# A change to a kernel

A Trainium2 kernel in raw Bass. Each change is traced through the code before it is run; then its result is given, and at the end why.

## The inputs

From the reference program:

~~~python
D_MODEL = 1024
BATCH = 1
SEQ = 256
DEPTH = 2
GRID_W = 64
CTX_LEN = 256
N_MIXERS = 3
MIX_CONV = 0
MIX_ATTN = 1
MIX_MLSTM = 2
NORM_EPS = 1e-6
FFN_HIDDEN = 2816
CONV_WIDTH = 3
ATTN_HEAD_DIM = 128
ATTN_Q_HEADS = D_MODEL // ATTN_HEAD_DIM
ATTN_KV_HEADS = 2
ATTN_GROUP = ATTN_Q_HEADS // ATTN_KV_HEADS
ATTN_Q_DIM = ATTN_Q_HEADS * ATTN_HEAD_DIM
ATTN_KV_DIM = ATTN_KV_HEADS * ATTN_HEAD_DIM
ATTN_QKV_DIM = ATTN_Q_DIM + 2 * ATTN_KV_DIM
Q_BLOCK = 128
ROPE_THETA = 10000.0
MLSTM_HEADS = 4
MLSTM_DV = D_MODEL // MLSTM_HEADS
MLSTM_DK = MLSTM_DV // 2
MLSTM_CHUNK = 64
MLSTM_KD = MLSTM_HEADS * MLSTM_DK
MLSTM_N_GATES = 4 * MLSTM_HEADS
MLSTM_KVG_DIM = MLSTM_KD + D_MODEL + MLSTM_N_GATES
MLSTM_IN_DIM = MLSTM_KVG_DIM + MLSTM_KD + D_MODEL
N_MEM = 256
D_MIX = D_MODEL
SB_HEADS = 8
SB_HEAD_DIM = (D_MIX // 2) // SB_HEADS
SB_WIDTH = SB_HEADS * SB_HEAD_DIM
SB_BLOCK = 128
RET_HEADS = 4
RET_HEAD_DIM = (D_MIX // 2) // RET_HEADS
RET_WIDTH = RET_HEADS * RET_HEAD_DIM
def setup_inputs(seed=0):
    out = dict(first_inputs(seed))
    for name, value in second_inputs(seed + 1).items():
        if name != "x":
            out[name + "_2"] = value
    return out
def setup_inputs(seed=0):
    import zlib
    import numpy as np
    out = dict(_drawn_inputs(seed))
    spreads = {}
    factors = {'attn_q_g': 6.551,
     'attn_k_g': 6.704,
     'mix_norm_2': 3.548,
     'sb_norm_2': 4.801,
     'ret_norm_2': 5.603,
     'xa_norm_2': 8.0,
     'mem_norm_2': 7.642,
     'peer_norm_2': 8.139,
     'final_norm_2': 32.161}
    for name, (base, spread) in spreads.items():
        noise = np.random.default_rng([zlib.crc32(name.encode()), seed]).standard_normal(out[name].shape)
        drawn = base * np.exp(spread * noise) if base else spread * noise
        out[name] = jnp.asarray(drawn.astype(out[name].dtype))
    for name, factor in factors.items():
        out[name] = (out[name] * factor).astype(out[name].dtype)
    return out
~~~

## The kernel

This version passes the check below. Parts that the changes do not touch are left out, as marked.

~~~python
from contextlib import ExitStack, contextmanager
import numpy as np
P = 128
D = 1024
KD = D // P
TOK = 256
F = 2816
KF = F // P
SLOTS = 4
MOD_UNITS = 144
MOD_TILE = [3, 0, 4, 5, 1, 6, 2, 7]
MOD_BY_PE, MOD_BY_DVE = (1, 4, 6), (0, 2, 3, 5, 7)
EARLY = 2 * KD
LATE_PAIRS = (MOD_UNITS - EARLY) // 2
JUNK = 5
# ... lines 16 to 27 left out
PH, PK, NK = 8, 16, 128
SPAN = 384
CTX, LAT = slice(0, TOK), slice(TOK, 2 * TOK)
ROUTING, SPREAD, TRIP = NK // 4, 4, 12
GROUPS = TOK // SPREAD
TRIPS, TRIP_GROUPS = (NK - ROUTING) // TRIP, TRIP * 2 // 3
SPREAD_BEHIND = (1, 2, 3, 4, 6, 7, 8, 9)
# ... lines 35 to 56 left out
class Tally:
    def __init__(self, name):
        self.name, self.n, self.loops = name, 0, []
    def at(self, n):
        value = n
        for reg, per in self.loops:
            value = reg * per + value
        return value
    def next(self, k=1):
        self.n += k
        return self.at(self.n)
    def value(self, ahead=0):
        return self.at(self.n + ahead)
@contextmanager
def repeat(eng, trips, tallies, per):
    start = {t.name: t.n for t in tallies}
    with eng.Fori(0, trips) as i:
        for t in tallies:
            if per.get(t.name):
                t.loops.append((i, per[t.name]))
        yield i
        went = {t.name: t.n - start[t.name] for t in tallies if t.n != start[t.name]}
        wanted = {name: per.get(name) for name in went}
        assert went == wanted, (went, wanted)
    for t in tallies:
        if per.get(t.name):
            t.loops.pop()
            t.n = start[t.name] + trips * per[t.name]
def two_blocks(nc, io):
# ... lines 86 to 90 left out
    with ctx:
# ... lines 92 to 115 left out
        room = (nc.sbuf_usable_end - region) // 4
        class Area:
            def __init__(self, start, cols):
                self.at, self.end = start, start + cols
            def take(self, name, cols, dt=f32, **dims):
                start, self.at = self.at, self.at + cols
                assert self.at <= self.end, (name, self.at - self.end)
                tile = nc.alloc_sbuf_tensor_at(name, [P, cols], dt, offset=region + 4 * start)[:, :]
                if dims:
                    (k, n), = dims.items()
                    tile = tile.rearrange(f"p ({k} t) -> p {k} t", **{k: n})
                return tile
        HOT, H2, ACTS, AHEAD = 7 * SPREAD * P, KD * TOK, 8 * TOK, 8
        hot_area = Area(0, HOT)
        h2_area = Area(HOT + AHEAD, 2 * H2)
# ... lines 131 to 137 stand in the diff
        acts_in = acts_area.take("acts_in", 4 * TOK, b=4)
        late_raw = h2_area.take("late_raw", 4 * UNIT)
        h2_area = Area(HOT + AHEAD, 2 * H2)
        area = arena()
        x1 = area.take("x1", KD * 512, k=KD)
# ... lines 143 to 146 left out
        up_at = area.at - arena_at
# ... lines 148 to 157 left out
        h3_hi = arena(2 * KD * 512 + AHEAD).take("h3_hi", KD * TOK, f32r, k=KD)
        h3_lo = arena(3 * KD * 512 + AHEAD).take("h3_lo", KD * TOK, f32r, k=KD)
        up3_hi = arena(up_at + AHEAD).take("up3_hi", HALF * TOK, f32r, k=HALF)
        up3_lo = arena(up_at + HALF * 512 + AHEAD).take("up3_lo", HALF * TOK, f32r, k=HALF)
# ... lines 162 to 165 left out
        mod_junk = area.take("mod_junk", JUNK * UNIT)
# ... lines 167 to 170 left out
        area.at += AHEAD
# ... lines 172 to 178 left out
        area.at += AHEAD
        mixed_hi = area.take("mixed_hi", KD * TOK, f32r, k=KD)
        mixed_lo = area.take("mixed_lo", KD * TOK, f32r, k=KD)
        area.at += 2 * 512 - AHEAD
        base = area.at - arena_at
# ... lines 184 to 189 left out
        z_at = area.at - arena_at
# ... lines 191 to 199 left out
        mem_hi = Area(acts_at, ACTS).take("mem_hi", KD * TOK, f32r, k=KD)
        mem_lo = Area(0, HOT).take("mem_lo", KD * TOK, f32r, k=KD)
# ... lines 202 to 205 left out
        area.at += AHEAD
# ... lines 207 to 220 left out
        area.at += 2 * TOK
        choice = area.take("choice", 3 * TOK, a=3)
        weight_of = arena().take("weight_of", NK * TOK, j=NK)
        y_rows = arena(4096).take("y_rows", 2 * D, s=2)
        rows_out = arena(2048).take("rows_out", 2 * D, s=2)
# ... lines 226 to 233 stand in the diff
        hot_gated = hot_area_rows.take("hot_gated", 4 * SPREAD * P, f32r)\
            .rearrange("p (b q a n) -> p b q a n", b=2, a=2, q=SPREAD)
        weighed = hot_area.take("weighed", 2 * TOK, b=2)
        weighed_hi = hot_area.take("weighed_hi", 2 * TOK, f32r, b=2)
        weighed_lo = hot_area.take("weighed_lo", 2 * TOK, f32r, b=2)
        cond_rows = Area(0, HOT).take("cond_rows", 2 * D, s=2)
        cond_row = Area(acts_at, ACTS).take("cond_row", 2 * D)[0:1, :]
# ... lines 241 to 243 left out
        probs = hot[:, 0:1024].rearrange("p (b n) -> p b n", b=2)
        probs_t = hot[:, 1024:2048].rearrange("p (b n) -> p b n", b=2)
        with_sin = hot[:, 2048:3072].rearrange("p (b g t) -> p b g t", b=2, g=2)
        turn_q = hot[:, 3072:3072 + P]
        inverse_tile = hot[:, 3072:3072 + TOK]
        inverse_cos, inverse_sin = hot[:, 2048:2048 + TOK], hot[:, 2048 + TOK:2048 + 2 * TOK]
        swapped = hot[:, 2560:2560 + 2 * TOK].rearrange("p (b t) -> p b t", b=2)
        q_heads = qk[:, 0:4, :].rearrange("p c (g t) -> p (c g) t", g=2)
        q_squares = qk_squares[:, 0:4, :].rearrange("p c (g t) -> p (c g) t", g=2)
        def const(name):
            c = CONSTS.index(name) * P
            return consts[:, c:c + P]
        def mix_const(name):
            c = MIX_CONSTS.index(name) * P
            return tables_m[:, c:c + P]
        after = P * len(MIX_CONSTS)
# ... lines 260 to 264 left out
        ps = [ps_pairs[n // 2][:, n % 2 * 512:(n % 2 + 1) * 512] for n in range(8)]
        sum_row = late_junk[0:1, 0:512]
        def in_pairs(columns):
            return columns.rearrange("p (a t) -> p t a", a=2)
        def pairs_of(bank):
            return bank.rearrange("p (t a) -> p t a", a=2)
        def by_halves(tile):
            return tile.rearrange("p (a t) -> p a t", a=2)
        def unpaired(bank):
            return bank.rearrange("p (t a) -> p a t", a=2)
# ... lines 275 to 295 left out
        unit_used = sem("unit_used")
        for name in [
            "mod_used_pe",
            "mod_used_dve",
            "late_full0", "late_full1",
            "late_used",
# ... lines 302 to 316 left out
            "evacuated",
            "head_summed", "head_rooted", "head_inverted", "head_scaled", "head_normed", "head_turned", "head_ready",
            "score_ready", "max_ready", "exp_ready", "prob_ready", "flipped", "flip_copied", "pv_ready", "o_copied",
            "z_ready", "z_copied", "soft_ready", "stick_in", "stick_summed", "stick_arg", "stick_exp", "broken", "broken_o",
            "ret_scored", "ret_decayed", "ret_o",
            "mixed_ready", "mean_ready", "centred",
# ... lines 323 to 329 stand in the diff
            sem(name)
        S = sems
        def tallies():
            return {n: Tally(n) for n in S}
        block = ctx.enter_context(nc.Block())
        @block.sync
        def _(sp):
            unit = Tally("unit_used")
            def issue(src, cols=UNIT):
                n = unit.n
                if n >= SLOTS:
                    sp.wait_ge(S["low_ready"], unit.value(1 - SLOTS))
                sp.dma_start(raw[:, n % SLOTS * UNIT:n % SLOTS * UNIT + cols], src).then_inc(raw_full[n % SLOTS], 16)
                unit.next()
            def stream(src, count, first=0):
# ... lines 345 to 349 left out
                if trips:
                    with repeat(sp, trips, [unit], {"unit_used": 8}) as i:
# ... lines 352 to 355 left out
            def stream_down(src, half):
                with repeat(sp, KD // 4, [unit], {"unit_used": 8}) as i:
# ... lines 358 to 370 left out
            by_pe, by_dve = Tally("mod_used_pe"), Tally("mod_used_dve")
            by_dve.n = JUNK + len(MOD_BY_DVE)
            for s in range(8):
                if s in MOD_BY_PE:
                    sp.wait_ge(S["mod_used_pe"], by_pe.next())
                else:
                    sp.wait_ge(S["mod_used_dve"], by_dve.next())
# ... lines 378 to 393 left out
            spilled, weighted = [Tally("spilled0"), Tally("spilled1")], Tally("weighted")
            for layer in range(LAYERS):
# ... lines 396 to 405 left out
                def acts_load(pair, slot, stored=1):
                    if stored:
                        sp.wait_ge(S[f"spilled{slot}"], spilled[slot].next(16 * stored))
# ... lines 409 to 413 left out
                sp.wait_ge(S["weighted"], weighted.next(2))
                acts_load(2, 0, 0)
                with repeat(sp, NK // 4 - 2, [unit, *spilled], {"unit_used": 4, "spilled0": 16, "spilled1": 16}) as i:
# ... lines 417 to 420 left out
                sp.wait_ge(S["weighted"], weighted.next(NK - 6))
                weighted.next(4)
                acts_load(PAIRS - 1, 1, 0)
            assert unit.n == UNITS
# ... lines 425 to 433 left out
        def _(pool):
            T = tallies()
            all_t = list(T.values())
# ... lines 437 to 446 left out
            for layer in range(LAYERS):
                pool.wait_ge(S["low_ready"], T["high_ready"].value())
# ... lines 449 to 458 left out
        def _(pe):
            T = tallies()
            all_t = list(T.values())
            unit = T["unit_used"]
            def take():
                slot = unit.n % SLOTS
                pe.wait_ge(S["low_ready"], unit.next())
                return [part[:, slot * UNIT:(slot + 1) * UNIT] for part in (high, low)]
# ... lines 467 to 498 left out
            def wait(name, k=1):
                pe.wait_ge(S[name], T[name].next(k))
# ... lines 501 to 503 left out
            def norm_sums(sq, cols, gathered=True, alone=True):
                def add(k):
# ... lines 506 to 572 left out
            def down_tiles(cols):
                def hidden_tile(k):
                    if k in (0, HALF - 1):
                        pe.wait_ge(S["product_ready"], T["product_ready"].value(2 - (k == 0)))
# ... lines 577 to 599 left out
            def out_tiles(rhs, n, ready=None, gained=False, begun=None):
                for o in range(KD):
# ... lines 602 to 605 left out
                    if gained and o >= 2:
                        pe.wait_ge(S["split"], T["split"].value(o - 1))
# ... lines 608 to 625 left out
            def to_sbuf(n, rhs, t, fresh=False, rows=0, between=None, ready=None, woven=False):
                if T["evacuated"].n:
                    pe.wait_ge(S["evacuated"], T["evacuated"].value(-rows))
# ... lines 629 to 641 left out
            def rows_to_sbuf(lhs, cols, token_tiles, between=None, bank=0):
                if T["evacuated"].n and bank == 0:
                    pe.wait_ge(S["evacuated"], T["evacuated"].value())
# ... lines 645 to 729 left out
            for k in range(KD):
                if k < 2:
                    pe.wait_ge(S["product_ready"], T["product_ready"].value(1 + k))
# ... lines 733 to 806 left out
            def layer_sums():
                wait("gathered")
                pe.wait_ge(S["squared"], T["squared"].value())
# ... lines 810 to 814 left out
            for layer in range(LAYERS):
# ... lines 816 to 831 left out
                pe.wait_ge(S["evacuated"], T["evacuated"].value())
                kept = T["evacuated"].n
# ... lines 834 to 837 left out
                def keys_kept(c):
                    pe.wait_ge(S["evacuated"], T["evacuated"].at(kept + c + 1))
# ... lines 840 to 927 left out
                pe.wait_ge(S["evacuated"], T["evacuated"].value(-2))
# ... lines 929 to 940 left out
                pe.wait_ge(S["evacuated"], T["evacuated"].value())
# ... lines 942 to 947 left out
                pe.wait_ge(S["evacuated"], T["evacuated"].value())
# ... lines 949 to 970 left out
                    mm.then_inc(unit_used, 1)
                    if u == 0:
                        norm_scale(whole, alone=False)
                T["evacuated"].next(24)
                T["split"].next(16)
# ... lines 976 to 981 stand in the diff
                    for q in range(SPREAD):
                        out = pairs_of(ps[2 + g % 2 * 2 + q // 2][:, q % 2 * TOK:(q % 2 + 1) * TOK])
                        mm = pe.matmul(out, hot_rows[:, 1 + g % 2, q, :], hot_gated[:, g % 2, q].rearrange("p a n -> p n a"),
                                       start=True, stop=True)
                    mm.then_inc(S["spread"], 1)
                with repeat(pe, ROUTING // 4, all_t, {"unit_used": 4, "gelu_done": 4}):
                    for e in range(4):
                        hidden(e)
                wait("choice_ready")
                for a in (2, 0, 1):
# ... lines 992 to 1001 stand in the diff
                    wait("weighted")
                    w = take()
                    for s in range(2):
                        for half in range(2):
                            mm = paired3(ps[4 + 2 * s + half][:, :],
                                         [part[:, b, s * P:(s + 1) * P] for part in (weighed_hi, weighed_lo)],
                                         [part[:, half * 512:(half + 1) * 512] for part in w], first, last,
                                         skip_group_check=True)
                            if last and (layer == LAYERS - 1 or (s, half) == (0, 1)):
                                mm.then_inc(S["rows_done"], 1)
# ... lines 1012 to 1015 left out
                with repeat(pe, NK // 4 - 2, all_t, {"unit_used": 4, "weighted": 4}):
# ... lines 1017 to 1019 left out
                if layer == LAYERS - 1:
                    for s in range(2):
                        for k in range(KD):
                            pe.matmul(ps[4 + 2 * s + k // 4][:, k % 4 * P:(k % 4 + 1) * P], x2[:, k, s * P:(s + 1) * P], ident,
                                      start=False, stop=False, skip_group_check=True)
# ... lines 1025 to 1031 left out
                wait("rows_copied", 2)
                for k in range(KD):
                    flip_rows(0, k)
                wait("rows_copied")
                for k in range(KD):
                    if k == KD // 2:
                        wait("row_copied")
                    mm = flip_rows(1, k)
                    if k % 2:
                        mm.then_inc(S["rows_flipped"], 1)
# ... lines 1042 to 1044 left out
        def _(act):
            T = tallies()
            all_t = list(T.values())
            def wait(name, k=1):
                act.wait_ge(S[name], T[name].next(k))
            def refill():
                n = T["unit_used"].n - 1
                slot, value = n % SLOTS, 16 * (n // SLOTS + 2)
                for reg, per in T["unit_used"].loops:
                    assert per % SLOTS == 0
                    value = reg * (per // SLOTS * 16) + value
                act.wait_ge(raw_full[slot], value)
                act.activation(high[:, slot * UNIT:(slot + 1) * UNIT], raw[:, slot * UNIT:(slot + 1) * UNIT], ACT.Copy)\
                    .then_inc(S["high_ready"], 1)
            def used(k=1):
                for n in range(k):
                    wait("unit_used")
# ... lines 1062 to 1067 stand in the diff
            def squares(x, sq, cols, first=None):
                for k in range(KD):
                    square(x, sq, k, cols, first)
            def residual_squares(x, sq, cols, units, table=True, gained=None):
                if table:
                    act.preload_act_table_set("sqrt_and_others")
                for o in range(KD):
# ... lines 1075 to 1077 left out
                    act.wait_ge(S["residual_added"], T["residual_added"].value(2))
                    if gained:
                        hi, gain_at = gained
                        act.activation(hi[:, o, :], x[:, o, :], ACT.Copy, scale=gain_at(o))                            .then_inc(S["normed"], 1)
# ... lines 1082 to 1095 left out
            def high_of(hi, whole, used_behind):
                for k in range(KD):
                    wait("scaled")
                    act.activation(hi[:, k, :], whole(k), ACT.Copy).then_inc(S["normed"], 1)
                    used(used_behind.get(k, 0))
            def down_units(n):
                with repeat(act, n // 8, all_t, {"unit_used": 8}):
                    used(8)
            def late_load(slot, pair):
                act.wait_ge(S["late_used"], T["late_used"].value(1))
                act.dma_start(late_raw[:, slot * 2 * UNIT:(slot + 1) * 2 * UNIT], io["mod_late"][pair])\
                    .then_inc(S[f"late_full{slot}"], 16)
            def activate_tiles(n, func, t, late=None, last=False):
                def tile(f, pair):
                    wait("unit_used")
                    wait("product_ready")
                    act.activation(by_halves(act_out[:, f % 2, 0:t]), unpaired(ps[f % 2][:, 0:t]), func).then_inc(S["activated"], 1)
                    if pair is not None:
                        late_load((late + f + 1) % 2, pair + 1)
                        T["late_used"].next(4)
                    refill()
                    used()
                is_late = late is not None
                with repeat(act, n // 4, all_t, {"unit_used": 8, "product_ready": 4, "late_used": 16 * is_late}) as i:
# ... lines 1120 to 1123 left out
            def to_sbuf(outs, func=ACT.Copy, first=0):
                for u, out in enumerate(outs, first):
                    wait("unit_used")
                    act.activation(by_halves(out), unpaired(ps[u % 4][:, 0:out.shape[-1]]), func).then_inc(S["evacuated"], 1)
                    refill()
            def rows_to_sbuf(outs, units, bank=0):
                used(units)
                for s, out in enumerate(outs):
                    act.activation(out, ps[bank + s][:, 0:out.shape[-1]], ACT.Copy).then_inc(S["evacuated"], 1)
            def softmax_heads(items, scale, keys, out, n_out, ahead=None):
                def flip(n):
                    wait("flipped")
                    act.activation(probs_t[:, n % 2, 0:keys], ps[2 + n % 2][:, 0:keys], ACT.Copy)\
                        .then_inc(S["flip_copied"], 1)
                def result(n):
                    wait("pv_ready")
                    act.activation(out(*items[n]), ps[4 + n % 2][:, 0:n_out * P].rearrange("p (o t) -> p o t", o=n_out),
                                   ACT.Copy).then_inc(S["o_copied"], 1)
# ... lines 1142 to 1163 left out
            both = slice(0, 512)
# ... lines 1165 to 1167 left out
            act.activation(sum_row, ps[7][0:1, :], ACT.Copy).then_inc(S["row_kept"], 1)
            for s in range(SLOTS):
                act.wait_ge(raw_full[s], 16)
                act.activation(high[:, s * UNIT:(s + 1) * UNIT], raw[:, s * UNIT:(s + 1) * UNIT], ACT.Copy)\
# ... lines 1172 to 1198 left out
            def heads_to_sbuf(parts, first):
                for u, (out, squared) in enumerate(parts):
# ... lines 1201 to 1203 left out
                    act.activation(by_halves(squared), bank, ACT.Square).then_inc(S["evacuated"], 1)
# ... lines 1205 to 1216 left out
            def values():
                used(1)
                for s in range(4):
                    act.activation(av[:, s, :], ps[2 + s][:, 0:KVH * HD], ACT.Copy).then_inc(S["evacuated"], 1)
# ... lines 1221 to 1227 left out
            for layer in range(LAYERS):
# ... lines 1229 to 1243 left out
                gates_kept = T["evacuated"].value()
                for hd in range(SBH):
                    wait("z_ready")
                    act.activation(z[:, hd * SPAN:(hd + 1) * SPAN], ps[hd % 4][:, 0:SPAN], ACT.Copy, scale=SBD ** -0.5)\
                        .then_inc(S["z_copied"], 1)
                for half in range(2):
                    wait("z_copied", 4)
                    part = slice(half * 4 * SPAN, (half + 1) * 4 * SPAN)
# ... lines 1252 to 1256 left out
                def memory_keys(c, bank):
                    wait("unit_used")
                    act.activation(by_halves(x_k[:, c, :]), unpaired(ps[bank][:, 0:TOK]), ACT.Copy).then_inc(S["evacuated"], 1)
                    refill()
                def memory_values(half, banks):
                    used(4)
                    for s, n in enumerate(banks):
                        act.activation(x_v[:, s, half * 512:(half + 1) * 512], ps[n][:, :], ACT.Copy)\
# ... lines 1265 to 1281 left out
                for c in range(2):
                    act.activation(heads_o[:, 2 * c:2 * c + 2, :], ps[4 + c][:, :].rearrange("p (c t) -> p c t", c=2),
                                   ACT.Copy)
                wait("ret_o")
                for c in range(2):
                    mm = act.activation(r_qk[:, 2 * c:2 * c + 2, :], ps[6 + c][:, :].rearrange("p (c t) -> p c t", c=2),
                                        ACT.Copy)
# ... lines 1289 to 1307 left out
                residual_squares(x2, squares2, whole, 1, table=False, gained=(h2_hi, layer_gain(16)))
# ... lines 1309 to 1313 left out
                def last_queries():
                    wait("unit_used")
                    act.activation(by_halves(x_q[:, KD - 1, :]), unpaired(ps[(KD - 1) % 4][:, 0:TOK]), ACT.Copy)\
                        .then_inc(S["evacuated"], 1)
                    refill()
# ... lines 1319 to 1322 left out
                def tile_high(k):
                    wait("scaled")
                    act.activation(h2_hi[:, k, :], scaled_tile_of(k), ACT.Copy)\
                        .then_inc(S["tile_high"], 1)
                for u in range(4):
                    for c in query_tiles(u):
                        wait("unit_used")
                        act.activation(by_halves(p_q_hi[:, c, :]), unpaired(ps[c % 4][:, 0:TOK]), ACT.Copy)\
                            .then_inc(S["evacuated"], 1)
                        refill()
# ... lines 1333 to 1339 left out
                    for s in range(2):
                        act.activation(scores[:, s, 4 * u:4 * u + 4, :],
                                       ps[key_bank(u) + s][:, :].rearrange("p (c k) -> p c k", c=4), ACT.Copy,
                                       scale=key_scale[:, s:s + 1])\
                            .then_inc(S["evacuated"], 1)
                    refill()
                T["evacuated"].next(24)
                def held(j, refilled=True):
                    wait("unit_used")
                    if refilled and j % 2 == 0:
                        wait(f"spilled{j // 2 % 2}", 16)
                    act.activation(by_halves(acts_out[:, j % 4, :]), unpaired(ps[j % 2][:, 0:TOK]), ACT.Gelu)\
# ... lines 1352 to 1357 stand in the diff
                wait("x2_stored", 16)
                for j in range(4):
                    held(j, False)
                    if j % 2:
                        spill(j, j // 2)
                with repeat(act, ROUTING // 4 - 3, all_t, {"unit_used": 4, "gelu_done": 4, "spilled0": 16, "spilled1": 16}) as i:
                    for j in range(4):
                        held(j)
                        if j % 2:
                            spill(j, i * 2 + (2 + j // 2))
                wait("best_ready")
                act.activation(ps[7][:, 0:TOK], choice[:, 2, :], ACT.Exp).then_inc(S["gate_exp"], 1)
                for j in range(ROUTING - 8, ROUTING):
                    held(j)
                    if j % 2:
                        spill(j, j // 2)
                for a, out in ((2, gates_of), (0, picked[:, 1, :]), (1, picked[:, 0, :])):
                    wait("choice_flipped")
                    act.activation(out, ps[4 + a][:, 0:TOK], ACT.Copy).then_inc(S["picked_ready"], 1)
                def keep_spread(g, first):
                    wait("spread")
# ... lines 1379 to 1392 stand in the diff
                    used(4)
                act.dma_start(x2, x2_dram).then_inc(S["x2_back"], 16)
                if layer == LAYERS - 1:
                    act.dma_start(gain_rows, io["final_rows"]).then_inc(S["gain_loaded"], 16)
                act.preload_act_table_set("sqrt_and_others")
# ... lines 1398 to 1401 left out
                wait("rows_done")
                for half in range(2):
                    act.activation(y_rows[:, 0, half * 512:(half + 1) * 512], ps[4 + half][:, :], ACT.Copy)\
                        .then_inc(S["rows_copied"], 1)
                wait("unit_used")
                act.activation(y_rows[:, 1, 0:512], ps[6][:, :], ACT.Copy).then_inc(S["rows_copied"], 1)
                refill()
                for b in range(4):
                    T["residual_added"].next()
                    act.wait_ge(S["residual_added"], T["residual_added"].value(2))
                    for k in (2 * b, 2 * b + 1):
                        act.activation(h2_hi[:, k, :], x2[:, k, :], ACT.Copy,
# ... lines 1414 to 1422 left out
            for n in range(4):
                wait("rows_done")
# ... lines 1425 to 1429 left out
            for s in range(2):
                act.wait_ge(S["row_gained"], 2 * s + 1)
                wait("row_inverted")
                act.activation(rows_out[:, s, 0:512], y_rows[:, s, 0:512], ACT.Copy, scale=row_inverse[:, s:s + 1])\
                    .then_inc(S["left_ready"], 1)
        @block.vector
        def _(dve):
            T = tallies()
            all_t = list(T.values())
            def wait(name, k=1):
                dve.wait_ge(S[name], T[name].next(k))
# ... lines 1441 to 1443 left out
            def settle():
                dve.wait_ge(S["dve_step"], T["dve_step"].value())
# ... lines 1446 to 1467 left out
            def gather(sq, k, cols, part=None):
                wait("squared")
                if 1 <= k < KD - 1:
# ... lines 1471 to 1473 left out
                    mark(dve.tensor_tensor(new, old, sq[:, k, cols], ALU.add))
# ... lines 1475 to 1479 left out
            def low_parts(units):
                for _ in range(units):
                    slot = T["high_ready"].n % SLOTS
                    col = slice(slot * UNIT, (slot + 1) * UNIT)
                    wait("high_ready")
                    lower(low[:, col], raw[:, col], high[:, col]).then_inc(S["low_ready"], 1)
            def product_tiles(n, t, split=True, late=None):
# ... lines 1487 to 1491 left out
                def products(f, j):
                    wait("unit_used", 2)
                    wait("activated")
                    a, b = by_halves(act_out[:, f % 2, 0:t]), unpaired(ps[2 + f % 2][:, 0:t])
                    if not split:
                        dve.tensor_tensor(by_halves(conv_in[:, j, :]), a, b, ALU.mult).then_inc(S["product_ready"], 1)
# ... lines 1498 to 1511 left out
            def add_tile(o, j, layer, sub, streams, x=x1, banks=ps[4:6]):
                for n, (c, stream) in enumerate(streams):
                    col = ((layer * 9 + sub * 3 + 2) * KD) * 2 + stream
                    out, old = x1[:, j, c] if x is x1 else x[:, j, :], x1[:, j, c]
                    if len(streams) == 2:
                        bank = unpaired(ps[4 + o][:, :])[:, n, :]
                    else:
                        bank, out, old = unpaired(banks[o][:, 0:TOK]), by_halves(out), by_halves(old)
                    ins = dve.scalar_tensor_tensor(out=out, in0=bank, scalar=mod[:, bass.ds(j * 2 + col, 1)], in1=old,
                                                   op0=ALU.mult, op1=ALU.add)
                ins.then_inc(S["residual_added"], 1)
            def add_down(layer, sub, streams):
                with repeat(dve, KD // 4, all_t, {"unit_used": 8, "high_ready": 8}) as i:
# ... lines 1525 to 1544 left out
            def add_last(layer, sub, cols, streams, units, x=x1, sq=squares1, gained=None, then=None, first=ps[4:6]):
                for o in range(KD):
# ... lines 1547 to 1552 left out
                    if gained:
                        dve.wait_ge(S["residual_added"], T["residual_added"].value(o + 3))
# ... lines 1555 to 1557 left out
                    gather(sq, o, cols if x is x1 else slice(0, TOK))
# ... lines 1559 to 1561 left out
            def late_sum(slot, u, stream):
                dve.wait_ge(S["late_used"], T["late_used"].next())
                dve.tensor_tensor_reduce(out=late_junk,
                                         in0=late_raw[:, (2 * slot + u) * UNIT:(2 * slot + u + 1) * UNIT], in1=cond_rows[:, stream, :],
                                         scale=1.0, scalar=0.0, op0=ALU.mult, op1=ALU.add,
                                         accum_out=mod_sums[:, 0, 2 * u + stream:2 * u + stream + 1])\
                    .then_inc(S["late_used"], 1)
            def late_end(pair):
                dve.wait_ge(S["late_used"], T["late_used"].value(1))
                c = pair * 4 + 2 * EARLY
                mark(dve.tensor_tensor(mod[:, bass.ds(c, 4)], mod_sums[:, 0, 0:4], vecs[:, bass.ds(c + V_MODB, 4)], ALU.add))
# ... lines 1573 to 1579 left out
            def add_gained(parts, first, begun=ps[4:6]):
                for o in range(KD):
                    wait("unit_used")
                    total = unpaired((begun if o < 2 else ps[4:6])[o % 2][:, 0:TOK])
                    mark(dve.tensor_tensor(total, total, by_halves(x2[:, o, :]), ALU.add))
                    settle()
                    dve.tensor_copy(by_halves(x2[:, o, :]), total).then_inc(S["residual_added"], 1)
                    wait("normed")
                    dve.scalar_tensor_tensor(out=by_halves(parts[1][:, o, :]), in0=total,
                                             scalar=layer_vecs[:, first + o:first + o + 1],
                                             in1=by_halves(parts[0][:, o, :].bitcast(f32)), op0=ALU.mult, op1=ALU.subtract)\
# ... lines 1591 to 1595 left out
            def softmax_heads(count, scale, keys, parts, n_out, low_behind=None):
# ... lines 1597 to 1613 left out
                for n in range(count + 3):
                    if n < count:
                        top_of(n)
                    if 1 <= n <= count:
                        normalise(n - 1)
                    if n == low_behind:
                        low_parts(1)
                    if n >= 3:
# ... lines 1622 to 1628 stand in the diff
            wait("cond_ready")
            hold()
            n_dve = 2 * len(MOD_BY_DVE)
            for half in range(2):
                c = 16 * half
                units = list(enumerate(MOD_BY_DVE))
                for turn in ([[(u, s, stream) for u, s in units] for stream in range(2)] if half == 0 else
# ... lines 1636 to 1638 left out
                    for u, s, stream in turn:
                        n = T["mod_used_dve"].n % JUNK
                        dve.wait_ge(mod_full[s], 16 * half + 16)
                        dve.wait_ge(S["mod_used_dve"], T["mod_used_dve"].next())
                        dve.tensor_tensor_reduce(out=mod_junk[:, n * UNIT:(n + 1) * UNIT],
                                                 in0=mod_raw[:, s * UNIT:(s + 1) * UNIT], in1=cond_rows[:, stream, :],
                                                 scale=1.0, scalar=0.0, op0=ALU.mult, op1=ALU.add,
                                                 accum_out=mod_sums[:, half, 2 * u + stream:2 * u + stream + 1])\
                            .then_inc(S["mod_used_dve"], 1)
# ... lines 1648 to 1653 left out
                dve.tensor_tensor(mod[:, c:c + n], ps[half][:, 0:n], vecs[:, c + V_MODB:c + V_MODB + n], ALU.add)\
                    .then_inc(S["mod_added"], 1)
                dve.wait_ge(S["mod_used_dve"], T["mod_used_dve"].value(JUNK))
                mark(dve.tensor_tensor(mod[:, c + n:c + n + n_dve], mod_sums[:, half, :],
                                       vecs[:, c + n + V_MODB:c + n + V_MODB + n_dve], ALU.add))
                settle()
            dve.wait_ge(S["mod_added"], 2 + EARLY // 8)
            def make_gain(layer, sub):
                c = (layer * 3 + sub) * 2 * KD
                mark(dve.scalar_tensor_tensor(out=gain[:, c:c + 2 * KD], in0=mod_col(layer, sub, 1, 0, 0, 2 * KD),
                                              scalar=1.0, in1=vecs[:, V_NORMG + c:V_NORMG + c + 2 * KD],
                                              op0=ALU.add, op1=ALU.mult))
# ... lines 1666 to 1671 left out
            both = slice(0, 512)
            two, one = [(CTX, 1), (LAT, 0)], [(LAT, 0)]
            def modulated(layer, sub, cols, streams, **first):
                def split(k):
                    for c, stream in streams:
                        wait("normed")
                        hi, lo = (h1_hi[:, k, c], h1_lo[:, k, c]) if len(streams) == 2 else (h3_hi[:, k, :], h3_lo[:, k, :])
                        ins = dve.scalar_tensor_tensor(out=lo, in0=h1[:, k, c], scalar=mod_col(layer, sub, 0, k, stream),
                                                       in1=hi.bitcast(f32), op0=ALU.add, op1=ALU.subtract)
# ... lines 1681 to 1685 left out
            def own_residual(k):
                T["residual_added"].next(k)
                dve.wait_ge(S["residual_added"], T["residual_added"].value(2))
# ... lines 1689 to 1709 left out
            def convolve(tiles):
# ... lines 1711 to 1713 left out
                for k in tiles:
                    mark(dve.scalar_tensor_tensor(out=dst(k)[:, :, 1:TOK], in0=src(k)[:, :, 0:TOK - 1], scalar=taps(k, 0),
                                                  in1=dst(k)[:, :, 1:TOK], op0=ALU.mult, op1=ALU.add))
                settle()
                for k in tiles:
                    mark(dve.scalar_tensor_tensor(out=dst(k)[:, :, 0:TOK - 1], in0=src(k)[:, :, 1:TOK], scalar=taps(k, 2),
                                                  in1=dst(k)[:, :, 0:TOK - 1], op0=ALU.mult, op1=ALU.add))
# ... lines 1721 to 1723 left out
            for k in range(KD):
                wait("unit_used")
                for out in (up_hi[:, k, :], conv_in[:, k, :]):
                    mark(dve.tensor_tensor(by_halves(out), by_halves(conv_out[:, k, :]), unpaired(ps[k % 4][:, :]), ALU.mult))
# ... lines 1728 to 1743 left out
            def turn_queries(c, bank):
# ... lines 1745 to 1750 left out
                dve.tensor_tensor(part, part, tmp, ALU.add).then_inc(S["head_ready"], 1)
            def turn_keys(bank):
# ... lines 1753 to 1757 left out
                dve.tensor_tensor(part, part, tmp, ALU.add).then_inc(S["head_ready"], 1)
# ... lines 1759 to 1797 left out
            for layer in range(LAYERS):
# ... lines 1799 to 1865 left out
                def stick_argument(hd):
                    wait("stick_summed")
                    col = slice(hd * SPAN, (hd + 1) * SPAN)
                    dve.tensor_tensor(stick[:, col], ps[hd % 4][:, 0:SPAN], z[:, col], ALU.add).then_inc(S["stick_arg"], 1)
# ... lines 1870 to 1947 left out
                def tile_low(k):
                    wait("tile_high")
                    lower(h2_lo[:, k, :], scaled_tile_of(k), h2_hi[:, k, :]).then_inc(S["tile_low"], 1)
# ... lines 1951 to 2007 left out
                mark(dve.tensor_tensor(cand, halves[:, :, 0, :].rearrange("p g (a o) -> p g a o", o=1).to_broadcast([P, 16, PK, PK]),
                                       halves_p[:, :, 1, :].rearrange("p g (o b) -> p g o b", o=1).to_broadcast([P, 16, PK, PK]),
                                       ALU.add))
# ... lines 2011 to 2026 left out
                for a in range(2):
# ... lines 2028 to 2033 left out
                    if a == 0:
                        mark(dve.tensor_reduce(choice[:, a, :], flat, AX.X, ALU.add))
# ... lines 2036 to 2038 left out
                        mark(dve.tensor_reduce(total, gates_exp, AX.X, ALU.add))
# ... lines 2040 to 2044 left out
                    else:
                        dve.tensor_reduce(choice[:, a, :], flat, AX.X, ALU.add).then_inc(S["choice_ready"], 1)
# ... lines 2047 to 2053 left out
                wide, gated = [P, 2, SPREAD, P], [P, SPREAD, 2, P]
                iota = ps[7][:, 0:P].rearrange("p (a q n) -> p a q n", a=1, q=1).to_broadcast(wide)
                def hot(g, first):
                    def across(tile, shape):
                        return tile[:, :, bass.ds(first, SPREAD)].rearrange("p a (q n) -> p a q n", n=1).to_broadcast(shape)
                    wait("spread")
                    dve.tensor_tensor(hot_rows[:, 0:2 + g % 2:1 + g % 2], iota, across(picked, wide), ALU.is_equal)\
                        .then_inc(S["rows_ready"], 1)
                    wait("rows_ready")
                    each = gates[:, :, bass.ds(first, SPREAD)].rearrange("p a (q n) -> p q a n", n=1)
                    dve.tensor_tensor(hot_gated[:, g % 2],
                                      hot_rows[:, 0].bitcast(f32).rearrange("p q (a n) -> p q a n", a=1).to_broadcast(gated),
                                      each.to_broadcast(gated), ALU.mult).then_inc(S["hot_ready"], 1)
                def collect(g, first):
                    wait("spread_kept")
                    sums = ps_pairs[1 + g % 2][:, :].rearrange("p (q n a) -> p a n q", q=SPREAD, a=2)
# ... lines 2070 to 2086 stand in the diff
                    b = m % 2
                    for out in (weighed_hi[:, b, :], weighed[:, b, :]):
                        mark(dve.tensor_tensor(out, acts_in[:, m % 4, :], weight_of[:, j, :], ALU.mult))
                    settle()
                    lower(weighed_lo[:, b, :], weighed[:, b, :], weighed_hi[:, b, :]).then_inc(S["weighted"], 1)
                dve.wait_ge(S["spread_copied"], T["spread_copied"].value(2))
# ... lines 2093 to 2095 left out
                dve.wait_ge(S["low_ready"], T["high_ready"].value())
# ... lines 2097 to 2102 left out
                with repeat(dve, NK // 4 - 2, all_t, {"unit_used": 4, "dve_step": 8, "high_ready": 4,
# ... lines 2104 to 2118 left out
                dve.tensor_copy(y_rows[:, 1, 512:D], ps[7][:, :]).then_inc(S["row_copied"], 1)
                wait("x2_back", 16)
                def next_tiles(b):
                    for k in (2 * b, 2 * b + 1):
                        lower_gained(k, x2[:, k, :], (h2_hi, h2_lo),
                                     vecs2[:, LAYER_VECS + k:LAYER_VECS + k + 1])
                for b in range(4):
                    wait("rows_flipped")
                    dve.tensor_tensor(x2[:, 2 * b:2 * b + 2, :], ps[b][:, :].rearrange("p (k t) -> p k t", k=2),
                                      x2[:, 2 * b:2 * b + 2, :], ALU.add).then_inc(S["residual_added"], 1)
# ... lines 2129 to 2133 left out
                mark(dve.tensor_tensor(squares0[:, 0:2, :], squares0[:, 0:2, :], squares0[:, 2:4, :], ALU.add))
                settle()
                mark(dve.tensor_tensor(squares0[:, 0:2, :], squares0[:, 0:2, :], squares0[:, 4:6, :], ALU.add))
                settle()
                mark(dve.tensor_tensor(squares0[:, 0, :], squares0[:, 0, :], squares0[:, 1, :], ALU.add))
                wait("squared")
                settle()
                mark(dve.tensor_tensor(squares0[:, 0, :], squares0[:, 0, :], squares0[:, 6, :], ALU.add))
# ... lines 2142 to 2144 left out
            def gained_rows(s, half):
                n, cols = 2 * s + half, slice(half * 512, (half + 1) * 512)
                dve.wait_ge(S["row_squared"], n + 1)
                dve.tensor_tensor(y_rows[:, s, cols], ps[4 + n][:, :], gain_rows[:, cols], ALU.mult).then_inc(S["row_gained"], 1)
            def row_bias_of(s):
                dve.wait_ge(S["row_squared"], 2 * s + 1)
                dve.tensor_scalar(row_bias[:, s:s + 1], row_parts[:, 2 * s:2 * s + 1], 1.0 / D, 1e-6, ALU.mult, ALU.add)\
# ... lines 2152 to 2293 left out
~~~

## The check

Each version is built for the chip and then run in the instruction-level simulator with its race detector on. The run must end, and the outputs must be finite and agree with the reference within bounds. A version can fail by a data race, a semaphore race, a deadlock, NaN or inf, wrong values, a read of memory that it has not written, or a refusal by the build. The simulator fills memory that was never written with NaN and refuses most reads of bytes that still belong to an earlier tile.

## Change 1, to the kernel above

~~~diff
--- before.py
+++ after.py
@@ -131,7 +131,9 @@
         acts_at = HOT + 2 * H2 + 64
         acts_area = Area(acts_at, ACTS)
         arena_at, arena_cols = acts_at + ACTS, NK * TOK
-        assert arena_at + arena_cols <= room, (arena_at + arena_cols - room)
+        kept_at = arena_at + arena_cols
+        assert kept_at + 2 * TOK <= room, (kept_at + 2 * TOK - room)
+        hidden_sum = Area(kept_at, 2 * TOK).take("hidden_sum", 2 * TOK, b=2)
         def arena(first=0):
             return Area(arena_at + first, arena_cols - first)
         acts_out = acts_area.take("acts_out", 4 * TOK, b=4)
@@ -226,8 +228,9 @@
         gain_rows = arena(6144).take("gain_rows", D)
         square_rows = arena(7168).take("square_rows", 4 * 512, n=4)
         row_parts, row_bias, row_roots, row_inverse = [stats[:, 52 + c:52 + c + n] for c, n in ((0, 4), (4, 2), (6, 2), (8, 2))]
-        h2_hi = h2_area.take("h2_hi", KD * TOK, f32r, k=KD)
-        h2_lo = h2_area.take("h2_lo", KD * TOK, f32r, k=KD)
+        h2_parts = h2_area.take("h2_parts", 2 * KD * TOK, f32r)
+        h2_hi, h2_lo = [h2_parts[:, b * KD * TOK:(b + 1) * KD * TOK].rearrange("p (k t) -> p k t", k=KD) for b in range(2)]
+        h2_both = h2_parts.rearrange("p (b k a t) -> p k b t a", b=2, k=KD, a=2)
         hot = Area(0, HOT).take("hot", HOT)
         hot_area_rows = Area(0, HOT)
         hot_rows = hot_area_rows.take("hot_rows", 3 * SPREAD * P, f32r).rearrange("p (c q n) -> p c q n", c=3, q=SPREAD)
@@ -323,7 +326,7 @@
             "best_ready", "gate_exp", "choice_ready", "choice_flipped", "picked_ready",
             "rows_ready", "hot_ready", "spread", "spread_kept", "spread_copied",
             "spilled0", "spilled1", "acts_back0", "acts_back1",
-            "gelu_done", "weighted", "rows_done", "rows_copied", "row_copied", "rows_flipped",
+            "hidden_kept", "hidden_added", "gelu_done", "weighted", "rows_done", "rows_copied", "row_copied", "rows_flipped",
             "act_step", "dve_step",
             "gain_loaded", "row_squared", "row_biased", "row_rooted", "row_inverted", "row_gained", "left_ready", "right_ready", "out_stored",
         ]:
@@ -976,6 +979,17 @@
                 def hidden(e):
                     wait("gelu_done")
                     project(ps[e % 2][:, 0:TOK], h)
+                def hidden_both(e):
+                    wait("hidden_added")
+                    w = take()
+                    bank = ps[e % 2]
+                    for k in range(KD):
+                        tile = slice(k * P, (k + 1) * P)
+                        pe.matmul(bank.rearrange("p (b t a) -> p b t a", b=2, a=2), w[0][:, tile], h2_both[:, k],
+                                  start=(k == 0), stop=(k == KD - 1), skip_group_check=True)
+                        mm = pe.matmul(pairs_of(bank[:, 0:TOK]), w[1][:, tile], in_pairs(h2_hi[:, k, :]), start=False,
+                                       stop=(k == KD - 1), skip_group_check=True)
+                    mm.then_inc(unit_used, 1)
                 def spread(g):
                     wait("hot_ready")
                     wait("spread_copied")
@@ -992,10 +1006,12 @@
                     for s in range(2):
                         mm = pe.transpose(ps[4 + a][:, s * P:(s + 1) * P], choice[:, a, s * P:(s + 1) * P], ident)
                     mm.then_inc(S["choice_flipped"], 1)
-                with repeat(pe, TRIPS, all_t, {"unit_used": TRIP, "gelu_done": TRIP, "hot_ready": TRIP_GROUPS,
+                pe.wait_ge(S["gelu_done"], T["gelu_done"].value(2))
+                T["gelu_done"].next(TRIP * TRIPS)
+                with repeat(pe, TRIPS, all_t, {"unit_used": TRIP, "hidden_added": TRIP, "hot_ready": TRIP_GROUPS,
                                                "spread_copied": TRIP_GROUPS}):
                     for e in range(TRIP):
-                        hidden(e)
+                        hidden_both(e)
                         if e in SPREAD_BEHIND:
                             spread(SPREAD_BEHIND.index(e))
                 def output(b, first=False, last=False):
@@ -1062,6 +1078,7 @@
                     refill()
             T["gelu_done"].n = 2
             T["spread"].n = 2
+            T["hidden_added"].n = 2
             def square(x, sq, k, cols, first=None):
                 out = first if first is not None and k == 0 else sq[:, k, cols]
                 act.activation(out, x[:, k, cols], ACT.Square).then_inc(S["squared"], 1)
@@ -1352,6 +1369,16 @@
                         .then_inc(S["gelu_done"], 1)
                     T["gelu_done"].next()
                     refill()
+                def keep_hidden(j):
+                    wait("unit_used")
+                    act.activation(hidden_sum[:, j % 2, :], ps[j % 2][:, TOK:2 * TOK], ACT.Copy).then_inc(S["hidden_kept"], 1)
+                    T["hidden_kept"].next()
+                def held_sum(j):
+                    wait("hidden_added")
+                    if j % 2 == 0:
+                        wait(f"spilled{j // 2 % 2}", 16)
+                    act.activation(by_halves(acts_out[:, j % 4, :]), unpaired(hidden_sum[:, j % 2, :]), ACT.Gelu)                        .then_inc(S["gelu_done"], 1)
+                    T["gelu_done"].next()
                 def spill(j, pair):
                     act.wait_ge(S["gelu_done"], T["gelu_done"].value())
                     act.dma_start(acts_dram[pair], acts_out[:, j % 4 - 1:j % 4 + 1, :]).then_inc(S[f"spilled{j // 2 % 2}"], 16)
@@ -1379,14 +1406,17 @@
                     sums = ps_pairs[1 + g % 2][:, :].rearrange("p (q n a) -> p a n q", q=SPREAD, a=2)
                     act.activation(weight_of[:, :, bass.ds(first, SPREAD)], sums[:, 0], ACT.Copy).then_inc(S["spread_kept"], 1)
                 with repeat(act, TRIPS, all_t, {"unit_used": TRIP, "gelu_done": TRIP, "spread": TRIP_GROUPS,
+                                                "hidden_kept": TRIP, "hidden_added": TRIP,
                                                 "spilled0": 4 * TRIP, "spilled1": 4 * TRIP}) as i:
                     for j in range(TRIP):
-                        held(j)
-                        if j % 2:
-                            spill(j, i * (TRIP // 2) + (ROUTING // 2 + j // 2))
+                        keep_hidden(j)
                         if j in SPREAD_BEHIND:
                             g = SPREAD_BEHIND.index(j)
                             keep_spread(g, i * (SPREAD * TRIP_GROUPS) + SPREAD * g)
+                        refill()
+                        held_sum(j)
+                        if j % 2:
+                            spill(j, i * (TRIP // 2) + (ROUTING // 2 + j // 2))
                 for n in range(2):
                     T[f"spilled{n}"].next(16)
                 with repeat(act, NK // 4 - 4, all_t, {"unit_used": 4}):
@@ -1622,7 +1652,7 @@
                         lower_result(n - 3)
             T["gelu_done"].n = 2
             credit = {"mod_added": 2, "product_ready": 2, "residual_added": 2, "gelu_done": 2,
-                      "spread_copied": 2, "spread": 2, "mod_used_dve": JUNK, "late_used": 1}
+                      "spread_copied": 2, "spread": 2, "hidden_added": 2, "mod_used_dve": JUNK, "late_used": 1}
             for c, name in enumerate([name for name, n in credit.items() for _ in range(n)]):
                 dve.memset(stats[:, 32 + c:33 + c], 0.0).then_inc(S[name], 1)
             dve.memset(ones_row, 1.0).then_inc(S["ones_ready"], 1)
@@ -2070,17 +2100,26 @@
                     out = weight_of[:, :, bass.ds(first, SPREAD)]
                     dve.tensor_tensor(out, sums[:, 1], out, ALU.add).then_inc(S["spread_copied"], 1)
                     T["spread_copied"].next()
+                def add_hidden(e):
+                    wait("hidden_kept")
+                    kept = hidden_sum[:, e % 2, :]
+                    dve.tensor_tensor(kept, ps[e % 2][:, 0:TOK], kept, ALU.add).then_inc(S["hidden_added"], 1)
                 hold()
                 with repeat(dve, TRIPS, all_t, {"spread": TRIP_GROUPS, "hot_ready": TRIP_GROUPS, "rows_ready": TRIP_GROUPS,
-                                                "spread_kept": TRIP_GROUPS, "spread_copied": TRIP_GROUPS}) as i:
-                    for g in range(TRIP_GROUPS + 1):
-                        token = i * (SPREAD * TRIP_GROUPS) + SPREAD * g
-                        if g < TRIP_GROUPS:
-                            hot(g, token)
-                        if g:
-                            collect(g - 1, token - SPREAD)
-                        if g < TRIP_GROUPS:
+                                                "spread_kept": TRIP_GROUPS, "spread_copied": TRIP_GROUPS,
+                                                "hidden_kept": TRIP}) as i:
+                    token = lambda g: i * (SPREAD * TRIP_GROUPS) + SPREAD * g
+                    for e in range(TRIP):
+                        if e < 2:
+                            hot(e, token(e))
                             wait("hot_ready")
+                        add_hidden(e)
+                        if e in SPREAD_BEHIND:
+                            g = SPREAD_BEHIND.index(e)
+                            collect(g, token(g))
+                            if g + 2 < TRIP_GROUPS:
+                                hot(g + 2, token(g + 2))
+                                wait("hot_ready")
                 def weigh(m, j):
                     if m % 2 == 0:
                         wait(f"acts_back{m // 2 % 2}", 16)
~~~

### Trace

1. Hunks in order.
 - Space: `hidden_sum`, 512 f32 columns at `kept_at`, with a new assert.
 - `h2_hi`/`h2_lo` become slices of one f32r tile `h2_parts`; `h2_both` is a view `p k b t a`.
 - Two semaphores, `hidden_kept` and `hidden_added`.
 - PE: `hidden_both` on whole banks `ps[0]`/`ps[1]`; a `gelu_done` wait before the trips; the per-table changes.
 - ACT: `hidden_added` tally starts at 2; `keep_hidden`, `held_sum`; loop reordered, `refill` after `keep_spread`.
 - DVE: two more credit memsets; `add_hidden`; `hot`/`collect` interleaved with it.

2. Space. HOT = 3584, h2 ends at 3584+8+4096 = 7688, `acts_at` = 7744, `arena_at` = 9792, `kept_at` = 9792+32768 = 42560. The new end is 43072 columns, 2048 bytes more. `region` and `sbuf_usable_end` are not printed, so the total cannot be formed. Does the new tile lie under another one? `arena()` is bounded by `arena_cols`, so every arena tile ends at or before 42560; `weight_of` fills exactly to there.

3. `h2_parts` has 4096 columns, the same two 2048-column halves at the same addresses. `h2_both[:, k]` has strides b 2048, t 1, a 128 and shape [P,2,128,2] = 512 elements. The output view is `bank.rearrange("p (b t a) -> p b t a", b=2, a=2)`, the same shape, one 2 KiB bank. The moving operand is 512 wide, the maximum. It has three free dimensions; the Trainium skill gives an operand a 4-D layout, so partition plus three is expressible. Writers still use `h2_hi`/`h2_lo`, both f32r views of this tile, so names and rounding stay consistent.

4. Values. At k=0 the first matmul with `start` clears the bank's bits and writes 512 columns: whi·hhi in 0:256, whi·hlo in 256:512. The second, `start=False`, adds wlo·hhi to columns 0:256, whose bits are set. At k=7 the first has `stop=True` and the second still adds; the skill's PSUM page says `last_mm` has no observable effect, and `skip_group_check=True` is given. The sum of the halves is the usual three products. Both halves are in (t a) order, and `unpaired(hidden_sum[:, j % 2, :])` undoes that before Gelu. The layout is consistent.

5. Handover from `hidden` to `hidden_both`. PE's `gelu_done` tally is 32 after ROUTING units in layer 0. `value(2)` = 34; credits 2 plus 32 Gelus give exactly 34, so `ps[0]` and `ps[1]` are read out. Can this wait hang? ACT issues `held(24..31)` before it waits for `choice_flipped`, and PE has issued all 32 hiddens. No. Then `.next(96)` leaves 128; layer 1's first `hidden` waits 129 with the semaphore at 130.

6. `hidden_added` on PE: unit e waits e+1; credits 2, and add j brings j+3. Unit 0 waits 1, unit 2 waits 3 = add 0 done, unit 50 waits 51 = add 48, unit 95 waits 96 = add 93. The bank being overwritten is therefore read by DVE, and ACT's copy preceded that through `hidden_kept`. Layer 1 unit 0 waits 97 against 98. On ACT the tally begins at 2, so `held_sum(0)` waits 3 = add 0, and layer 1's waits 99. DVE waits `hidden_kept` e+1 with no credit. All match.

7. Bank conflict: ACT reads `ps[e%2][256:512]`, DVE reads `ps[e%2][0:256]`. Could they overlap in time? `add_hidden` begins with `wait("hidden_kept")`, so no. PE writes the other bank meanwhile. Spread uses banks 2-5 and iota bank 7, all disjoint.

8. `hidden_sum` reuse: does `keep_hidden(j)` overwrite slot j%2 before Gelu j-2 has read it? For even j, `spill(j-1)` waited `gelu_done` through j-1. For odd j, `spill(j-2)` waited through j-2. Across a trip, j=0 follows `spill(11)`. DVE's read-write of j-2 is covered by the `hidden_added` wait in `held_sum(j-2)`. The slot is safe.

9. `acts_out`: `held_sum` waits `spilled` at even j: three waits for each slot per trip, 48 = 4·TRIP. Spill pairs are unchanged. Tally checks on ACT: `unit_used` 12, `gelu_done` 12, `hidden_kept` 12, `hidden_added` 12, `spread` 8. On PE: `unit_used` 12, `hidden_added` 12, 8 and 8. The builder's `went == wanted` holds.

10. DVE loop by hand. e=0: hot(0), add 0. e=1: hot(1), add 1, collect(0), hot(2). e=2: add 2, collect(1), hot(3). e=3: collect(2), hot(4). e=4: collect(3), hot(5). e=5: add only. e=6: collect(4), hot(6). e=7: collect(5), hot(7). e=8, 9: collect(6), collect(7). e=10, 11: adds. There are 8 hots and 8 collects; every counter advances 8, `hidden_kept` 12. Tokens reach 7·32+28 = 252, plus 4 = 256. Each hot is followed by `wait("hot_ready")`, so row 0 of `hot_rows` is not overwritten early. hot(g) waits `spread` g+1, meaning spread(g-2) finished reading the double buffers.

11. Deadlock search. At e=1, PE's spread(0) needs hot(0), issued before add 0. ACT does keep 1, keep_spread(0), refill, then waits add 1; DVE's add 1 needs only keep 1. collect(0) needs keep_spread(0), already ahead of ACT's wait. Middle, e=6: spread(4) needs hot(4), issued at DVE's e=3, and collect(2), also e=3. hidden_both(7) needs add 5. End, e=9: spread(7) needs hot(7) from e=7 and collect(5). Moving `refill` behind `keep_spread(g)` delays unit e+4, while spread(g) stands right after unit e on PE. No cycle.

12. `refill` uses the `unit_used` tally; printed `keep_spread` lines do not change it, so the slot is right. Credits: the list was 18, now 20, so memsets reach stats column 32+19 = 51, and `row_parts` begins at 52. Column 50/51 users in the omitted lines cannot be seen; these memsets come at the start of DVE's stream.

13. `add_hidden` operands: one PSUM input, one SBUF, fp32, output equal to its SBUF input. Legal on VectorE. ACT's Copy of PSUM to SBUF is legal.

14. Later use of `ps[0]`/`ps[1]` by `flip_rows` follows `rows_copied` from ACT, which had already waited for add 95 in `held_sum`. Ordered.

15. Weighing: no fault was found. The riskiest access is PE overwriting a whole `ps[e%2]`, which two engines now read; `wait("hidden_added")` in `hidden_both`, together with the wait for `gelu_done` plus 2, closes it. What remains open is the unprinted space margin of 2 KiB, the three-dimensional moving operand, and stats columns 50-51. The forecast is that the version passes.

Verdict before the run: it passes the check (chance of passing: 84 in 100).

### Result

The version passed the check. It also gave the right result on a Trainium2 chip.

## Why change 1 passed

A near version read memory that it had not written, or went out of bounds:

~~~text
RuntimeError: Attempt to read data for sbuf tensor h2_both_120 (id: 91) accessed memory that's potentially conflicting with
  - h2_hi_118 (line 123, 
~~~

From that version to this one:

~~~diff
--- before.py
+++ after.py
@@ -229,7 +229,7 @@
         square_rows = arena(7168).take("square_rows", 4 * 512, n=4)
         row_parts, row_bias, row_roots, row_inverse = [stats[:, 52 + c:52 + c + n] for c, n in ((0, 4), (4, 2), (6, 2), (8, 2))]
-        h2_hi = h2_area.take("h2_hi", KD * TOK, f32r, k=KD)
-        h2_lo = h2_area.take("h2_lo", KD * TOK, f32r, k=KD)
-        h2_both = Area(HOT + AHEAD, 2 * H2).take("h2_both", 2 * KD * TOK, f32r).rearrange("p (b k a t) -> p k b t a", b=2, k=KD, a=2)
+        h2_parts = h2_area.take("h2_parts", 2 * KD * TOK, f32r)
+        h2_hi, h2_lo = [h2_parts[:, b * KD * TOK:(b + 1) * KD * TOK].rearrange("p (k t) -> p k t", k=KD) for b in range(2)]
+        h2_both = h2_parts.rearrange("p (b k a t) -> p k b t a", b=2, k=KD, a=2)
         hot = Area(0, HOT).take("hot", HOT)
         hot_area_rows = Area(0, HOT)
~~~

The riskiest point is how the new wide matmul reads its moving operand. `hidden_both` reads `h2_both[:, k]`, while ACT and DVE write the bytes as `h2_hi` and `h2_lo`. In this version all three names are views of one tensor, `h2_parts`, taken once with `h2_area.take("h2_parts", 2 * KD * TOK, f32r)`. The read therefore finds bytes written under its own tensor.

The near version called `Area(HOT + AHEAD, 2 * H2).take("h2_both", ...)`. This made a second `alloc_sbuf_tensor_at` over the same addresses. Its message says a read of `h2_both_120` touched memory potentially conflicting with `h2_hi_118`. That matches the check's stated rule: most reads of bytes that still belong to an earlier tile are refused. The replaced lines differ in tensor ownership only; offsets and shapes are equal. The near version on a chip: not run.

The second risk is the reuse of `ps[e % 2]`, whose halves go to ACT and DVE. `add_hidden` starts with `wait("hidden_kept")`, so the two reads do not share the bank in time, as the skill's PSUM page requires. `wait("hidden_added")` in `hidden_both` holds the next overwrite: with two credits, unit 2 waits for 3, which is add 0. The wait for `T["gelu_done"].value(2)` covers the handover from `hidden`.

The trace in hindsight. The forecast was right. Step 3 decided the point that the near version failed: "Writers still use `h2_hi`/`h2_lo`, both f32r views of this tile". Steps 5 to 8 close the bank handover, the two-reader order and the `hidden_sum` reuse; their counts (34, 128 against 130, 97 against 98) come out the same. The run settles the unprinted space margin of step 2 and, in the build and on the chip, the moving operand with three free dimensions of step 3. It also shows no harm from the extra credit columns 50 and 51 of step 12. Step 14 rested on `flip_rows`, whose body is left out, and step 12 partly on unprinted uses of `stats`.

To carry over. When a change reads two existing SBUF tiles through one joined view, check that the view and the written names come from a single allocation, since this simulator refuses most reads through a second tensor of bytes that were written under another tensor's name. Where one PSUM bank gains a second reading engine, check both the order between the readers and the wait before the next matmul into it.
